# A change to a kernel

A Trainium2 kernel in Tile. Each change is traced through the code before it is run; then its result is given, and at the end why.

## The inputs

From the reference program:

~~~python
D_MODEL = 1024
BATCH = 1
SEQ = 2048
DEPTH = 1
DEC_BATCH = 1
DEC_SEQ = 32
PAST_LEN = 512
CHUNK = 64
N_GROUPS = 4
GROUP_WIDTH = D_MODEL // N_GROUPS
MIX_WIDTH = N_GROUPS * GROUP_WIDTH
CONV_WIDTH = 31
CONV_HIST = CONV_WIDTH - 1
RWKV_HEAD = 64
RWKV_HEADS = GROUP_WIDTH // RWKV_HEAD
DECAY_RANK = 32
AAA_RANK = 32
GATE_RANK = 64
POOL_WINDOWS = (2, 4, 8, 16)
POOL_GROUPS = len(POOL_WINDOWS)
POOL_CH = GROUP_WIDTH // POOL_GROUPS
POOL_HIST = max(POOL_WINDOWS) - 1
HEAD_DIM = 64
N_Q_HEADS = GROUP_WIDTH // HEAD_DIM
N_KV_HEADS = 2
GQA_GROUP = N_Q_HEADS // N_KV_HEADS
WINDOW = 128
WIN_CHUNKS = WINDOW // CHUNK
D_FF = -(-(8 * D_MODEL) // (3 * 256)) * 256
A_COLS = 2 * GROUP_WIDTH
B_COLS = 3 * GROUP_WIDTH + DECAY_RANK + AAA_RANK + GATE_RANK
C_COLS = GROUP_WIDTH
D_COLS = (N_Q_HEADS + 2 * N_KV_HEADS) * HEAD_DIM
IN_COLS = A_COLS + B_COLS + C_COLS + D_COLS
IN_SPLITS = (A_COLS, A_COLS + B_COLS, A_COLS + B_COLS + C_COLS)
RMS_EPS = 1e-6
LN_EPS = 1e-5
~~~

The reference program's inputs, by name, type and shape:

~~~text
x_prompt: float32 [1, 2048, 1024]
x_sample: float32 [1, 32, 1024]
cache_conv: float32 [1, 1, 30, 256]
state_rwkv: float32 [1, 1, 4, 64, 64]
state_rwkv_shift: float32 [1, 1, 896]
cache_pool: float32 [1, 1, 15, 256]
cache_k: float32 [1, 1, 128, 2, 64]
cache_v: float32 [1, 1, 128, 2, 64]
norm_mix_g: float32 [1, 1024]
w_in: float32 [1, 1024, 2176]
conv_w: float32 [1, 31, 256]
conv_b: float32 [1, 256]
conv_ln_g: float32 [1, 256]
conv_ln_b: float32 [1, 256]
rwkv_mu: float32 [1, 896]
rwkv_w0: float32 [1, 256]
rwkv_w2: float32 [1, 32, 256]
rwkv_a0: float32 [1, 256]
rwkv_a2: float32 [1, 32, 256]
rwkv_g2: float32 [1, 64, 256]
rwkv_k_k: float32 [1, 256]
rwkv_k_a: float32 [1, 256]
rwkv_r_k: float32 [1, 4, 64]
rwkv_gn_g: float32 [1, 256]
rwkv_gn_b: float32 [1, 256]
pool_w: float32 [1, 4, 64, 64]
pool_scale: float32 [1, 256]
attn_q_norm: float32 [1, 64]
attn_k_norm: float32 [1, 64]
attn_sinks: float32 [1, 4]
w_out: float32 [1, 1024, 1024]
norm_ffn_g: float32 [1, 1024]
ffn_w_gate: float32 [1, 1024, 2816]
ffn_w_up: float32 [1, 1024, 2816]
ffn_w_down: float32 [1, 2816, 1024]
~~~

## The kernel

This version passes the check below. Parts that the changes do not touch are left out, as marked.

~~~python
import math
from contextlib import ExitStack
import concourse.bass as bass
import concourse.tile as tile
from concourse import mybir
from concourse.masks import make_identity
F32 = mybir.dt.float32
F32R = mybir.dt.float32r
BF16 = mybir.dt.bfloat16
AF = mybir.ActivationFunctionType
ALU = mybir.AluOpType
AX = mybir.AxisListType
PSUM = bass.MemoryType.PSUM
DRAM = bass.MemoryType.DRAM
ADD, SUB, MUL, MAX = ALU.add, ALU.subtract, ALU.mult, ALU.max
RMS_EPS = 1e-6
LN_EPS = 1e-5
GN_EPS = 64e-5
NEG = -1e30
class Seg:
    def __init__(self, name, T, PT, L, col):
        self.name, self.T, self.PT, self.L, self.col = name, T, PT, L, col
        self.NT = T // PT
        self.CPT = PT // L
        self.NC = T // L
def layer(tc, ins, outs):
    nc = tc.nc
    V, S, G, TE = nc.vector, nc.scalar, nc.gpsimd, nc.tensor
    x_p, x_s = ins["x_prompt"][0], ins["x_sample"][0]
    SEQ, D = x_p.shape
    DS = x_s.shape[0]
    KT = D // 128
# ... lines 33 to 36 left out
    DFF = w_gate.shape[1]
    NF = DFF // 128
    TB = 256
    NB = SEQ // TB
    SB = 1 if NB > 1 else 0
    ctx = ExitStack()
    XRB = 6
    PWP = 3000
    RSD = 1
    EVP = 3000
    OFF = {'R': 1000, 'Y': 1000}
    NQ = "sb"
    NT_ = ("mm",)
    PB0 = 90000
    SD = nc.scalar
    LOV = ()
    RP = ""
    YB = 1
    WHB = 3
    YT = "rk"
    KH = 8
    KI = 8
    KO = 4
    ORD = "ARnNBSOPLCYD"
    AO = "qgc,gqc".split(",")
    ORDS = "ARnNBSOPLCYD,ARPDCLOY".split(",")
    RI = 1
    CB = 2
    AUB = 2
    M = V if 1 else G
    LV0 = [[int(y) for y in x] for x in "0,13".split(",")]
    HG = 2
    NFE = 2
    FNP = 1000
    SEP = 0
    T2 = "gg,gt,ktok,btok,vtok".split(",")
    LWT = "ee"
    DLY = dict(zip("RPCLO", (int(x) for x in "10001")))
    PG = "syk"
    GB = 2
    AB = 2
    BB = 1
    TRB = 2
    ZB = 1
    R1P = "at"
    SCP = "at"
    def mm3(out, ah, al, bh, bl, first, last, more=False):
        TE.matmul(out, ah, bh, start=first, stop=False, skip_group_check=more)
        TE.matmul(out, ah, bl, start=False, stop=False, skip_group_check=more)
        TE.matmul(out, al, bh, start=False, stop=last, skip_group_check=more)
    def mm2(out, ahl, bh, bl, first, last):
        TE.matmul(out, ahl, bh, start=first, stop=False)
        TE.matmul(out, ahl, bl, start=False, stop=last)
    def add2(acc, ps):
        V.tensor_tensor(acc, acc, ps[0:DS], op=ADD)
        V.tensor_tensor(acc, acc, ps[DS:2 * DS], op=ADD)
    dpool = ctx.enter_context(tc.tile_pool(name="dram", bufs=1, space=DRAM))
    x2d = dpool.tile([SEQ + DS, D], F32, name="x2d")
    cp = ctx.enter_context(tc.tile_pool(name="cp", bufs=1))
    ident = cp.tile([128, 128], F32, name="ident")
    make_identity(getattr(nc, "_nc", nc), ident)
    nhalf = cp.tile([128, 12], F32, name="nhalf")
    G.memset(nhalf, -0.5)
    def rsqrt(out, in_, scale, eps):
        n = in_.shape[-1]
        with tc.high_priority(offset=PWP):
            (V if RSD else G).tensor_scalar(out, in_, scale, eps, op0=MUL, op1=ADD)
            G.tensor_tensor(out, out, nhalf[: in_.shape[0], :n], op=ALU.pow)
    def norm_prep(psq, sts, xts, gbc, outs=None):
        n = len(xts)
        R = max(r for _, r in xts)
        for i, (xt, rows) in enumerate(xts):
# ... lines 109 to 114 left out
        for i, (xt, rows) in enumerate(xts):
            o = outs[i] if outs else xt
            V.scalar_tensor_tensor(o[:rows], xt[:rows], sts[:rows, 1, i:i + 1], gbc[:rows], op0=MUL, op1=MUL)
    def norm_tr(pst, xn, rows, hi, lo, cols):
        for g in range(KT // 4):
            ps = pst[g % len(pst)]([128, 4, 128], "xps")
            for j in range(4):
                k = 4 * g + j
                TE.transpose(ps[:, j, :rows], xn[:rows, k * 128:(k + 1) * 128], ident[:rows, :rows])
            h = hi[:, 4 * g:4 * g + 4, cols:cols + rows]
            with tc.high_priority(offset=EVP):
                S.activation(h, ps[:, :, :rows], AF.Copy)
                V.tensor_tensor(lo[:, 4 * g:4 * g + 4, cols:cols + rows], ps[:, :, :rows], h.bitcast(F32), op=SUB)
    p1 = ExitStack()
    c1 = p1.enter_context(tc.tile_pool(name="c1", bufs=1, side="left"))
    b3 = p1.enter_context(tc.tile_pool(name="b3", bufs=2, side="left"))
    p0 = ExitStack()
    pmm = p1.enter_context(tc.tile_pool(name="pmm", bufs=3, space=PSUM, side="left"))
    ppx = p1.enter_context(tc.tile_pool(name="ppx", bufs=8 - 3, space=PSUM, side="right"))
    b1 = p0.enter_context(tc.tile_pool(name="b1", bufs=1, side="right"))
    b2 = p0.enter_context(tc.tile_pool(name="b2", bufs=2, side="right"))
    b4 = p0.enter_context(tc.tile_pool(name="b4", bufs=1, side="right"))
    PSB = {"nx": 1, "rk": 2, "at": 2}
    def px(shape, name, tag="nx"):
        return ppx.tile(shape, F32, tag=tag, name=name, bufs=PSB[tag])
    def sbj(shape, name):
        return b2.tile(shape, BF16, tag="junk", name=name, bufs=1)
    PS = {"sb": sbj, "mm": lambda shape, name: pmm.tile(shape, F32, tag="mm", name=name)}
    for t_ in PSB:
        PS[t_] = lambda shape, name, t=t_: px(shape, name, t)
    gmix = cp.tile([128, D], F32, tag="gm", name="gmix")
    with tc.high_priority(offset=99000):
        nc.sync.dma_start(gmix, ins["norm_mix_g"].partition_broadcast(128).rearrange("p a d -> p (a d)"))
    rows = b2.tile([128, 2, TB], F32, tag="kt", name="rows", bufs=1)[:, 0, 0:128]
    spec = {}
    at = 0
    def vec(name, ap, n):
        nonlocal at
        SD.dma_start(rows[at:at + n], ap)
        spec[name] = (at, n)
        at += n
    def flat(name):
        t = ins[name]
        if len(t.shape) == 3:
            t = t.rearrange("o a b -> o (a b)")
        return t.rearrange("o (a p) -> (o a) p", p=128)
# ... lines 161 to 174 left out
    pv = c1.tile([128, at], F32, name="pv")
    V.tensor_copy(pv, pvp[:, :at])
    def P(name, j=0):
        a, n = spec[name]
        return pv[:, a + j:a + j + 1]
    def PR(name):
        a, n = spec[name]
        return pv[:, a:a + n]
    def derived(name, src, scale, add=0.0):
        n = spec[src][1]
        t = c1.tile([128, n], F32, name="d_" + name)
        V.tensor_scalar(t, PR(src), scale, add, op0=MUL, op1=ADD)
        return t
# ... lines 188 to 198 left out
    lw2 = c1.tile([128, 256], F32, name="lw2")
# ... lines 200 to 202 left out
    pw = c1.tile([128, 2, 128], F32, name="pw")
# ... lines 204 to 207 left out
    sinks = c1.tile([128, 4], F32, name="sinks")
    SD.dma_start(sinks, ins["attn_sinks"].partition_broadcast(128).rearrange("p a d -> p (a d)"))
    gkb = c1.tile([128, 64], F32, name="gkb")
    SD.dma_start(gkb, ins["attn_k_norm"].partition_broadcast(128).rearrange("p a d -> p (a d)"))
    bones = c1.tile([128, 128], F32, name="bones")
    M.memset(bones, 0.0)
    ind = c1.tile([128, 2, 4], F32, name="ind")
# ... lines 215 to 217 left out
        for hp in range(2):
            M.memset(ind[64 * e:64 * e + 64, hp, 2 * hp + e:2 * hp + e + 1], 1.0)
    half = c1.tile([128, 2], F32, name="half")
# ... lines 221 to 223 left out
    def tri_mask(name, blocks, L):
        t = c1.tile([blocks * L, 2 * L], F32, name=name)
        M.memset(t, 1.0)
        for c in range(blocks):
            for j, op in ((0, ALU.is_gt), (1, ALU.is_ge)):
                v = t[c * L:(c + 1) * L, j * L:(j + 1) * L]
                G.affine_select(v, v, pattern=[[1, L]], compare_op=op, fill=0.0, base=0, channel_multiplier=-1)
        return t
    amask = c1.tile([128, 4], F32, name="amask")
# ... lines 233 to 235 left out
    WINS = (2, 4, 8, 16)
    invw = c1.tile([128, 2], F32, name="invw")
    icnt = c1.tile([128, 2, 15], F32, name="icnt")
# ... lines 239 to 244 left out
    xpat = b2.tile([128, 8, 4, 8], F32, tag="t1", name="xpat", bufs=1)
# ... lines 246 to 250 left out
    xinit = c1.tile([128, 8, 32], F32, name="xinit")
# ... lines 252 to 254 left out
    for sg in (seg_p, seg_s):
        sg.mask = tri_mask("tri" + sg.name, sg.CPT, sg.L)
        n = sg.NC * (sg.L + 1)
        sg.d0 = c1.tile([128, n], F32, name="d0" + sg.name)
        M.memset(sg.d0, 1.0)
        M.memset(sg.d0.rearrange("p (a b) -> p a b", b=sg.L + 1)[:, :, 0:1], 0.0)
        sg.st = []
        for i in range(2):
            t = c1.tile([128, 2, 128], F32, name=f"st{sg.name}{i}")
            M.memset(t, 0.0)
            sg.st.append(t)
        sg.si = 0
    seg_p.z = c1.tile([128, 8, 128], F32, name="zbd")
    M.memset(seg_p.z, 0.0)
    if SEP:
        seg_s.z = c1.tile([DS, 8, DS], F32, name="zbds")
# ... lines 271 to 274 left out
    for i in range(CB):
        t = c1.tile([128, 4, 128], F32, name=f"cbd{i}")
        M.memset(t, 0.0)
        cbd.append(t)
    kt_s = c1.tile([128, 128 + DS], F32, name="kt_s")
    ck = b2.tile([128, 128], F32, tag="lnh", name="ck", bufs=1)
    SD.dma_start(ck, ins["cache_k"][0, 0].rearrange("t h d -> t (h d)"))
    vc_s = c1.tile([128, 2, 64], F32, name="vc_s")
    SD.dma_start(vc_s, ins["cache_v"][0, 0])
    ps = px([128, 128], "ckp")
# ... lines 285 to 288 left out
    sin = b2.tile([128, 2, 128], F32, tag="yo", name="sin", bufs=1)
# ... lines 290 to 293 left out
    ps = px([128, 2, 128], "sinp")
    for hp in range(2):
        TE.transpose(ps[:, hp, :], sin[:, hp, :], ident)
    V.tensor_copy(seg_s.st[0], ps)
    hist = b2.tile([32, 512], F32, tag="au", name="hist", bufs=AUB)
# ... lines 299 to 304 left out
    gb_s = c1.tile([128, 2, 30 + DS], F32, name="gb_s")
    uc_s = c1.tile([128, 2, 15 + DS], F32, name="uc_s")
    V.tensor_scalar(gb_s[:, :, 0:30], hps[:, 0, :, 0:30], 2.0, None, op0=MUL)
    V.tensor_copy(uc_s[:, :, 0:15], hps[:, 1, :, 0:15])
    carry = {s.name: c1.tile([128, 7], F32, name="carry" + s.name) for s in (seg_p, seg_s)}
    ktb = c1.tile([128, 128 + TB], F32, name="ktb")
    cuc = c1.tile([128, 2, 15], F32, name="cuc")
# ... lines 312 to 316 left out
    def load_unit(key, dma, n):
        parts = []
        if key in kept:
            while keep:
                nc.sync.dma_start(*keep.pop(0))
            for j in range(0, KT, 4):
                hl = b3.tile([128, 2, 4, 256], F32R, tag="whl", name="whl", bufs=WHB)
# ... lines 324 to 326 left out
        kept[key] = dpool.tile([KT // 4, 128, 2, 4, n], F32, name="wk_" + key)
        dv = LV0[nun[0]] if nun[0] < len(LV0) else LOV
        nun[0] += 1
        for j in range(0, KT, 4):
            hl = b3.tile([128, 2, 4, 256], F32R, tag="whl", name="whl", bufs=WHB)
            for i in range(4):
                raw = b3.tile([128, 256], F32, tag="xr", name="wraw", bufs=XRB)
# ... lines 334 to 342 left out
        return lambda k, w: (parts[k // 4][:, 0, k % 4, w], parts[k // 4][:, 1, k % 4, w])
    def load_win(c0, n):
        return load_unit(f"i{c0}", lambda r, k: nc.sync.dma_start(r[:, :n], w_in[k * 128:k * 128 + 128, c0:c0 + n]), n)
    ysx = c1.tile([128, 8, 2 * DS], F32R, name="ysx")
    ys_s = {m: (ysx[:, 2 * i:2 * i + 2, :DS], ysx[:, 2 * i:2 * i + 2, DS:]) for i, m in enumerate("abcd")}
    res_s = {}
    def yy(sg, ys):
        return ys_s if sg is seg_s else ys
    def rs(sg, res):
        return res_s if sg is seg_s else res["p"]
    def at_block(sg, b, o):
        return sg is seg_p or b == min(SB + DLY[o], NB - 1)
    def sgs(b, o):
        return [sg for sg in (seg_p, seg_s) if at_block(sg, b, o)]
    def segs(b):
        return [seg_p, seg_s] if b == SB else [seg_p]
    def norm_load(b):
        out = []
        for sg in segs(b):
            xts = []
            for i in range(sg.NT):
                xt = b1.tile([128, D], F32, tag="xt", name="xt", bufs=2)
# ... lines 365 to 367 left out
            st = b2.tile([128, 4, 2], F32, tag="xst", name="xst")
# ... lines 369 to 371 left out
    def norm(b, xn):
        xh = b1.tile([128, KT, TB + DS], F32R, tag="xh", name="xh")
        xl = b1.tile([128, KT, TB + DS], F32R, tag="xl", name="xl")
        for sg, xts in zip(segs(b), xn):
            for i, (xt, rows) in enumerate(xts):
                norm_tr([PS[x] for x in NT_], xt, rows, xh, xl, sg.col + i * 128)
        return xh, xl
    def transposed(b, xh, xl, res, c0, nm, evac):
        W = TB + DS if b == SB else TB
        wt = load_win(c0, nm * 128)
        pss = {}
        for k0 in range(0, KT, KH):
            for m in range(nm):
                if k0 == 0:
                    pss[m] = pmm.tile([128, 512], F32, tag="mm", name="pj")
# ... lines 387 to 393 left out
    def proj_b(b, xh, xl):
        res = {}
        for sg in segs(b):
            n = sg.name
            pool = b1 if sg is seg_s else b2
            rk = b1.tile([128, 4, sg.T], F32, tag="rk" + n, name="rk" + n, bufs=1)
            vv = b1.tile([128, 2, sg.T], F32, tag="vv" + n, name="vv" + n, bufs=2 if sg is seg_p else 1)
            la = b1.tile([128, 1, sg.T], F32, tag="la" + n, name="la" + n, bufs=1)
# ... lines 402 to 409 left out
        def ev_b(j0):
            def f(sg, r, m, ps):
                j = j0 + m
                u = b2.tile([128, sg.T + 1], F32, tag="u" + sg.name, name="u", bufs=2)
                cr = carry[sg.name][:, j:j + 1]
                S.activation(u[:, 1:], ps, AF.Copy)
                V.tensor_copy(u[:, 0:1], cr)
                x1 = r["rk"][:, j, :] if j < 4 else r["vv"][:, j - 4, :] if j < 6 else r["la"][:, 0, :]
                S.activation(x1, ps, AF.Copy, scale=omu[:, j:j + 1])
                V.scalar_tensor_tensor(x1, u[:, 0:sg.T], P("mu", j), x1, op0=MUL, op1=ADD)
                V.tensor_copy(cr, u[:, sg.T:sg.T + 1])
            return f
# ... lines 422 to 425 left out
    def proj(b, res, xh, xl):
        for sg in segs(b):
# ... lines 428 to 430 left out
            else:
                gb = b2.tile([128, 2, 30 + sg.T], F32, tag="gb" + n, name="gb" + n)
                uc = b2.tile([128, 2, 15 + sg.T], F32, tag="uc" + n, name="uc" + n, bufs=1)
            qkv = [b1.tile([128, 512], F32, tag="qkv", name="qkv" + n, bufs=2) for _ in range(sg.NT)]
# ... lines 435 to 444 left out
        def qkv_half(half_, c0):
            wt = load_win(c0, 256)
            pss = {}
            for k0, sg, i in ((k0, sg, i) for k0 in range(0, KT, KI) for sg in segs(b) for i in range(sg.NT)):
                if k0 == 0:
                    pss[sg.name, i] = pmm.tile([128, 512], F32, tag="mm", name="pjd")
# ... lines 451 to 457 left out
        def ev_gate(sg, r, m, ps):
            S.activation(r["gb"][:, m, 30:], ps, AF.Tanh, scale=0.5)
        def ev_val(sg, r, m, ps):
            V.scalar_tensor_tensor(r["gb"][:, m, 30:], r["gb"][:, m, 30:], 1.0, ps, op0=ADD, op1=MUL)
        def ev_c(sg, r, m, ps):
            S.activation(r["uc"][:, m, 15:], ps, AF.Copy)
            if sg is seg_p:
                V.tensor_copy(cuc[:, m], r["uc"][:, m, sg.T:])
# ... lines 466 to 475 left out
    def split_out(y, sg, yh, yl, j, src):
        h = yh[:, j, 0:sg.T]
        S.activation(h, src, AF.Copy)
        (G if "s" in PG else V).tensor_tensor(yl[:, j, 0:sg.T], src, h.bitcast(F32), op=SUB)
    def conv(sg, r, yh, yl):
        n, T = sg.name, sg.T
        gb = r["gb"]
        acc = b2.tile([128, 2, T], F32, tag="pa", name="acc" + n, bufs=3)
        for c in range(2):
            if sg is seg_s:
                for t in range(0, T, 16):
                    pr = b2.tile([128, 16, 31], F32, tag="pa", name="cpr", bufs=3)
# ... lines 488 to 496 left out
        flat = b2.tile([128, 512], F32, tag="lnh", name="lnh" + n, bufs=1)
        hh = flat[:, 0:2 * T].rearrange("p (c t) -> p c t", c=2)
        yn = flat.rearrange("p (i c) -> p i c", i=2)
        th = b2.tile([128, 2, T], F32, tag="pa", name="lnt" + n, bufs=3)
        PT, NT = sg.PT, sg.NT
        pa = px([128, NT, 256], "lna")
        st = b2.tile([128, 4, NT], F32, tag="lnst", name="lnst")
        bn = b2.tile([128, NT, 6], F32, tag="lnbn", name="lnbn")
# ... lines 505 to 520 left out
        V.scalar_tensor_tensor(hh, th, 1.0, hh, op0=ADD, op1=MUL)
        for c in range(2):
            split_out(None, sg, yh, yl, c, hh[:, c, :])
    def pool(sg, r, yh, yl, first):
        n, T = sg.name, sg.T
        uc = r["uc"]
        N = T + 15
        s1 = b2.tile([128, 2, N], F32, tag="pa", name="s1" + n, bufs=3)
        s2 = b2.tile([128, 2, N], F32, tag="pa", name="s2" + n, bufs=3)
        d = b2.tile([128, 2, T], F32, tag="pa", name="pd" + n, bufs=3)
# ... lines 531 to 540 left out
        ps = px([128, 2, T], "pps")
# ... lines 542 to 546 left out
    def attn_prep(sg, b, r):
        PT, NT = sg.PT, sg.NT
        samp = sg is seg_s
        st = b4.tile([128, 2, NT, 6], F32, tag="ast" + sg.name, name="ast", bufs=1)
        qns = []
        for i in range(NT):
            qkv = r["qkv"][i]
            qn = b4.tile([128, 8, 64], F32, tag="aqn", name="aqn", bufs=2)
# ... lines 555 to 559 left out
        for i, qn in enumerate(qns):
# ... lines 561 to 567 left out
            if last:
                ko = b4.tile([128, 2, 64], F32, tag="aqt", name="ko", bufs=1)
# ... lines 570 to 573 left out
            if not samp:
                vt = b4.tile([128, 128], F32, tag="avt", name="avt", bufs=3)
# ... lines 576 to 578 left out
    def attn(sg, b, i, r, yh, yl):
        n, PT = sg.name, sg.PT
        samp = sg is seg_s
        qkv, qn = r["qkv"][i], r["qns"][i]
        gi = b * seg_p.NT + i
        st = b4.tile([128, 12], F32, tag="ast2", name="ast2", bufs=1)
        tp = px([128, 3, 128], "atp", "at")
        for g in range(2):
            TE.transpose(tp[:, g, :PT], qn[:PT, 2 * g:2 * g + 2, :].rearrange("p h d -> p (h d)"), ident[:PT, :PT])
        TE.transpose(tp[:, 2, :PT], qn[:PT, 4:6, :].rearrange("p h d -> p (h d)"), ident[:PT, :PT])
        qt = b4.tile([128, 2, 128], F32, tag="aqt", name="aqt", bufs=1)
        S.activation(qt[:, :, :PT], tp[:, 0:2, :PT], AF.Copy, scale=gq8[:, 0:1])
        if samp:
            ktr, k0, c0, NK = kt_s, 128, 0, 128 + PT
        else:
            if i == 0:
                if gi:
                    S.activation(ktb[:, 0:128], ktb[:, TB:TB + 128], AF.Copy)
            ktr, k0 = ktb, 128 + i * 128
            c0 = k0 - 128 if gi else k0
            NK = k0 + 128 - c0
        V.tensor_scalar(ktr[:, k0:k0 + PT], tp[:, 2, :PT], P("gk"), None, op0=MUL)
        pr = b4.tile([128, 4, 256], F32, tag="apr", name="apr", bufs=1)
        for kv in range(2):
            sp = px([128, 2, 256], "asp", "at")
            o = slice(64 * kv, 64 * kv + 64)
            for g in range(2):
                TE.matmul(sp[:PT, g, :NK], qt[o, g, :PT], ktr[o, c0:c0 + NK], start=True, stop=True)
            if samp:
                V.tensor_copy(pr[:PT, 2 * kv:2 * kv + 2, :NK], sp[:PT, :, :NK])
            else:
                V.tensor_tensor(pr[:PT, 2 * kv:2 * kv + 2, :NK].rearrange("p g (a k) -> p g a k", k=64),
                                sp[:PT, :, :NK].rearrange("p g (a k) -> p g a k", k=64),
                                amask[:, 4 - NK // 64:].unsqueeze(1).unsqueeze(3).to_broadcast([128, 2, NK // 64, 64]), op=ADD)
        V.tensor_reduce(st[:PT, 0:4], pr[:PT, :, :NK], axis=AX.X, op=MAX)
        V.tensor_tensor(st[:PT, 0:4], st[:PT, 0:4], sinks[:PT], op=MAX)
        V.tensor_tensor(st[:PT, 4:8], sinks[:PT], st[:PT, 0:4], op=SUB)
        V.tensor_scalar(st[:PT, 0:4], st[:PT, 0:4], -1.0, None, op0=MUL)
        sm = b4.tile([128, 8], F32, tag="asm", name="asm", bufs=1)
        S.activation(sm[:PT, 4:8], st[:PT, 4:8], AF.Exp)
        for h in range(4):
            S.activation(pr[:PT, h, :NK], pr[:PT, h, :NK], AF.Exp, bias=st[:PT, h:h + 1], accum_out=sm[:PT, h:h + 1])
        V.tensor_tensor(st[:PT, 8:12], sm[:PT, 0:4], sm[:PT, 4:8], op=ADD)
        V.reciprocal(st[:PT, 8:12], st[:PT, 8:12])
        for h in range(4):
            S.activation(pr[:PT, h, :NK], pr[:PT, h, :NK], AF.Copy, scale=st[:PT, 8 + h:9 + h])
        if samp:
            vcur = qkv
            parts = [(0, 128, lambda kv: vc_s[:, kv, :]), (128, PT, lambda kv: vcur[:PT, 384 + 64 * kv:448 + 64 * kv])]
        else:
            vt = r["vts"][i]
            parts = [(NK - 128, 128, lambda kv: vt[:, 64 * kv:64 * kv + 64])]
            if NK == 256:
                vp = vprev[0]
                parts = [(0, 128, lambda kv: vp[:, 64 * kv:64 * kv + 64])] + parts
            vprev[0] = vt
        ot = px([128, 2, 128], "aot", "at")
        for kv in range(2):
            tpp = px([128, 2, 2, 128], "aptp", "at")
            pt = b4.tile([128, 2, 2, 128], F32, tag="apt", name="apt", bufs=1)
            for j, (k0, kn, vf) in enumerate(parts):
                for g in range(2):
                    TE.transpose(tpp[:kn, j, g, :PT], pr[:PT, 2 * kv + g, k0:k0 + kn], ident[:PT, :PT])
                S.activation(pt[:kn, j, :, :PT], tpp[:kn, j, :, :PT], AF.Copy)
            for j, (k0, kn, vf) in enumerate(parts):
                TE.matmul(ot[64 * kv:64 * kv + 64, :, :PT], vf(kv), pt[:kn, j, :, :PT], start=j == 0, stop=j == len(parts) - 1)
        cs = slice(i * 128, i * 128 + PT)
        h = yh[:, :, cs]
        S.activation(h, ot[:, :, :PT], AF.Copy)
        V.tensor_tensor(yl[:, :, cs], ot[:, :, :PT], h.bitcast(F32), op=SUB)
    def rtile(sg, shape, tag, bufs=1):
        if sg is seg_s and SEP and tag in ("ar", "bt", "kt", "tr", "kr", "gate", "bonus", "yo"):
            tag, bufs = tag + "s", 1
        return b2.tile(shape, F32, tag=tag, name=tag + sg.name, bufs=bufs)
    def rwkv_prep(sg, r):
        n, T, L, NC, PT = sg.name, sg.T, sg.L, sg.NC, sg.PT
        rk, vv, la = r["rk"], r["vv"], r["la"][:, 0, :]
        def tl(shape, tag, bufs=1):
            return rtile(sg, shape, tag, bufs)
        lat = la
        S.activation(lat[0:32], la[0:32], AF.Tanh)
        S.activation(lat[64:128], la[64:128], AF.Tanh, scale=0.5)
        V.tensor_scalar(lat[64:128], lat[64:128], 0.5, 0.5, op0=MUL, op1=ADD)
        lw = tl([128, 2, NC, L + 1], LWT)
        G.memset(lw[:, :, :, 0:1], 0.0)
        tw, ta, gate = tl([128, 2, T], "t1"), tl([128, 2, T], "t3"), tl([128, 2, T], "gate", GB)
        for nm, o in (("pw", slice(0, 32)), ("pa", slice(32, 64)), ("pg", slice(64, 128))):
            ps = px([128, 2, T], nm, R1P)
            for hp in range(2):
                TE.matmul(ps[:, hp, :], lw2[o, hp * 128:hp * 128 + 128], lat[o], start=True, stop=True)
            if nm == "pg":
                S.activation(gate, ps, AF.Copy)
                continue
            for hp in range(2):
                S.activation((tw if nm == "pw" else ta)[:, hp, :], ps[:, hp, :], AF.Tanh, scale=0.5,
                             bias=(hw0 if nm == "pw" else ha0)[:, hp:hp + 1])
        e2 = 0.5 * math.exp(-0.5)
        V.tensor_scalar(lw[:, :, :, 1:], tw.rearrange("p a (c l) -> p a c l", l=L), -e2, -e2, op0=MUL, op1=ADD)
        cb = tl([128, 2, NC, L + 1], "t2")
        for hp in range(2):
# ... lines 679 to 686 left out
        S.activation(ex, cmv, AF.Exp)
        S.activation(ei, cmv, AF.Exp, scale=-1.0)
        sq = tl([128, 2, T], "t2")
        kmod = tl([128, 2, T], "t4")
        ar = tl([128, 2, 2, T], "ar", AB)
        bt = tl([128, 2, T], "bt", BB)
        kt = tl([128, 2, T], "kt", BB)
        def ch(t):
            return t.rearrange("p (c l) -> p c l", l=L)
        for hp in range(2):
# ... lines 697 to 704 left out
        for hp in range(2):
            (G if "t" in PG else V).tensor_tensor(ch(kt[:, hp, :]), ch(kmod[:, hp, :]), ei[:, hp, :, 1:], op=MUL)
            V.scalar_tensor_tensor(kmod[:, hp, :], rk[:, hp, :], P("rk", hp), kmod[:, hp, :], op0=MUL, op1=MUL)
        pbn = px([128, 2, T], "pbn", R1P)
        for hp in range(2):
            TE.matmul(pbn[:, hp, :], bones, kmod[:, hp, :], start=True, stop=True)
        bonus = tl([128, 2, T], "bonus", GB)
        V.tensor_tensor(bonus, pbn, vv, op=MUL)
# ... lines 713 to 774 left out
        r.update(ar=ar, bt=bt, kt=kt, trs=trs, krs=krs, z=z, n2=n2, dd=dd, e0=e0, gate=gate, bonus=bonus)
    def rwkv(sg, b, r, last):
        n, T, L, NC, PT = sg.name, sg.T, sg.L, sg.NC, sg.PT
        ar, bt, kt, trs, krs, z, n2, dd, e0, gate, bonus, vv = (r[k] for k in (
            "ar", "bt", "kt", "trs", "krs", "z", "n2", "dd", "e0", "gate", "bonus", "vv"))
        def tl(shape, tag, bufs=1):
            return rtile(sg, shape, tag, bufs)
        sc_ = sg.st[sg.si]
        s0 = sg.st[1 - sg.si]
        for hp in range(2):
            V.tensor_scalar(s0[:, hp, :], sc_[:, hp, :], e0[:, hp:hp + 1], None, op0=MUL)
        sg.si = 1 - sg.si
        yo = tl([128, 2, T], "yo")
        yns = []
        vs = [None] * sg.NT
        def scan(i):
            tr, kr, kk_, bk_, vt, gg, gt = vs[i]
            wp = px([128, 2, 128], "wp", "rk")
            ww = tl([128, 4, 64], "ww")
            yp = px([128, 2, 128], "yp", "rk")
            for c in range(sg.CPT):
                g = i * sg.CPT + c
                o = slice(c * L, (c + 1) * L)
                s0 = sg.st[sg.si]
                s1 = sg.st[1 - sg.si]
                sg.si = 1 - sg.si
                sd = tl([128, 2, 128], "sd")
                for hp in range(2):
                    TE.matmul(wp[o, hp, :], gt[:, hp, o], s0[:, hp, :], start=True, stop=True)
                    S.activation(sd[:, hp, :], s0[:, hp, :], AF.Copy, scale=dd[:, hp, g:g + 1])
                V.tensor_tensor(ww[o], wp[o].rearrange("p a (e v) -> p (a e) v", v=64), gg[o, 1], op=ADD)
                pp_ = px([128, 2, 64], "pp", "rk")
                for hp in range(2):
                    for src, rhs, st, sp in ((bk_, ww, True, False), (kk_, vt, False, True)):
                        for e in range(2):
                            TE.matmul(pp_[64 * e:64 * e + 64, hp, :], src[o, 2 * hp + e, :], rhs[o, 2 * hp + e, :], start=st, stop=sp)
                for hp in range(2):
                    for e in range(2):
                        q = slice(64 * e, 64 * e + 64)
                        V.scalar_tensor_tensor(s1[q, hp, q], pp_[q, hp, :], dd[q, hp, g:g + 1], sd[q, hp, q], op0=MUL, op1=ADD)
                for hp in range(2):
                    TE.matmul(yp[o, hp, :], ar[:, hp, 1, g * L:(g + 1) * L], s0[:, hp, :], start=True, stop=False)
                    for e in range(2):
                        h = 2 * hp + e
                        w = slice(64 * e, 64 * e + 64)
                        TE.matmul(yp[o, hp, w], tr[o, h, L:2 * L], ww[o, h, :], start=False, stop=False)
                        TE.matmul(yp[o, hp, w], kr[o, hp, e, L:2 * L], vt[o, h, :], start=False, stop=e == 1)
            st = tl([128, 4, 8], "gst", 2)
            rs = tl([128, 8], "grs", 2)
            yn = tl([128, 4, 64], "gyn", 2)
            yv = yp[:PT].rearrange("p a (e v) -> p (a e) v", v=64)
            for h in range(4):
                V.bn_stats(st[:PT, h, 0:6], yv[:, h, :])
                V.bn_aggr(st[:PT, h, 6:8], st[:PT, h, 0:6])
            rsqrt(rs[:PT, 0:4], st[:PT, :, 7], 1.0, GN_EPS)
            V.scalar_tensor_tensor(rs[:PT, 4:8], st[:PT, :, 6], -1.0, rs[:PT, 0:4], op0=MUL, op1=MUL)
            for h in range(4):
                S.activation(yn[:PT, h, :], yv[:, h, :], AF.Identity, scale=rs[:PT, h:h + 1], bias=rs[:PT, 4 + h:5 + h])
            yns.append(yn)
        def local(i):
            tok = slice(i * PT, (i + 1) * PT)
            tr, kr = trs[i], krs[i]
            ta_ = px([128, 2, 256], "tka", "rk")
            for hp in range(2):
                w = slice(128 * hp, 128 * hp + 128)
                TE.transpose(ta_[:PT, 0, w], ar[:, hp, 0, tok], ident)
                TE.transpose(ta_[:PT, 1, w], kt[:, hp, tok], ident)
            au = tl([128, 2, 4, 64], "au", AUB)
# ... lines 843 to 897 left out
        if last:
            fin = sg.st[sg.si]
            so, sh = (rwkv_s, shift_s) if sg is seg_s else (rwkv_p, shift_p)
            fp = px([128, 2, 128], "fp", "rk")
            for hp in range(2):
                TE.transpose(fp[:, hp, :], fin[:, hp, :], ident)
            fs = tl([128, 2, 128], "sd")
            V.tensor_copy(fs, fp)
# ... lines 906 to 908 left out
            state_out(carry[n], 7, 1.0, sh[0].rearrange("o (a p) -> (o a) p", p=128))
        return yns, gate, bonus, yo
    def rwkv_out(sg, yns, gate, bonus, yo, yh, yl):
        PT = sg.PT
        for i, yn in enumerate(yns):
            yt = px([128, 2, 128], "yt", YT)
            for hp in range(2):
                TE.transpose(yt[:, hp, :PT], yn[:PT, 2 * hp:2 * hp + 2, :].rearrange("p a b -> p (a b)"), ident[:PT, :PT])
            for hp in range(2):
                S.activation(yo[:, hp, i * PT:(i + 1) * PT], yt[:, hp, :PT], AF.Identity, scale=P("gng", hp), bias=P("gnb", hp))
        (G if "y" in PG else V).tensor_tensor(yo, yo, bonus, op=ADD)
        (G if "y" in PG else V).tensor_tensor(yo, yo, gate, op=MUL)
        for hp in range(2):
            split_out(None, sg, yh, yl, hp, yo[:, hp, :])
    def state_out(src, m, scale, dst):
        ps = px([128, 128], "sto")
        TE.transpose(ps[:m, :], src, ident)
        t = b3.tile([32, 128], F32, tag="sto", name="sto", bufs=1)
        V.tensor_scalar(t[:m], ps[:m], scale, None, op0=MUL)
        nc.sync.dma_start(dst, t[:m])
    def y_tiles():
        ys = {}
        for m in "abcd":
            yh = b3.tile([128, 2, TB], F32R, tag="yh" + m, name="yh" + m, bufs=YB if m == "b" else 1)
            yl = b3.tile([128, 2, TB], F32R, tag="yl" + m, name="yl" + m, bufs=YB if m == "b" else 1)
            ys[m] = (yh, yl)
        return ys
    def is_last(sg, b):
        return sg is seg_s or b == NB - 1
    def mix_b(b, res, ys):
        with tc.high_priority(offset=int(RP)) if RP else ExitStack():
            outs_ = []
            for sg in sgs(b, "R"):
                if outs_:
                    mix_y(outs_, ys)
                    if not SEP:
                        rwkv_prep(sg, rs(sg, res))
                outs_ = [(sg, rwkv(sg, b, rs(sg, res), is_last(sg, b)))]
        return outs_
    def mix_y(outs_, ys):
        for sg, o in outs_:
            rwkv_out(sg, *o, *yy(sg, ys)["b"])
    def mix_p(b, res):
        for sg in sgs(b, "P"):
            r = rs(sg, res)
            attn_prep(sg, b, r)
            if is_last(sg, b):
                co, po = (conv_s, pool_s) if sg is seg_s else (conv_p, pool_p)
                for c in range(2):
                    w = slice(c * 128, c * 128 + 128)
                    state_out(r["gb"][:, c, sg.T:sg.T + 30], 30, 0.5, co[0, 0][:, w])
                    state_out(r["uc"][:, c, sg.T:sg.T + 15], 15, 1.0, po[0, 0][:, w])
    def mix_d(b, res, ys):
        for sg in sgs(b, "P"):
            for i in range(sg.NT):
                attn(sg, b, i, rs(sg, res), *yy(sg, ys)["d"])
    def mix_a(b, res, ys):
        for sg in sgs(b, "C"):
            conv(sg, rs(sg, res), *yy(sg, ys)["a"])
    def mix_c(b, res, ys):
        for sg in sgs(b, "L"):
            r = rs(sg, res)
            pool(sg, r, *yy(sg, ys)["c"], sg is seg_p and b == 0)
    def out_proj(b, ys):
        for q in range(D // 256):
            cw = slice(q * 256, q * 256 + 256)
            def dma(raw, k):
                if k < 6:
                    nc.sync.dma_start(raw, w_out[k * 128:k * 128 + 128, cw])
                    return
                for kv in range(2):
                    r = 768 + 128 * kv + 64 * (k - 6)
                    nc.sync.dma_start(raw[64 * kv:64 * kv + 64], w_out[r:r + 64, cw])
            wt = load_unit(f"o{q}", dma, 256)
            pss = {}
            for k0, sg, i in ((k0, sg, i) for k0 in range(0, KT, KO) for sg in sgs(b, "O") for i in range(sg.NT)):
                PT = sg.PT
                if k0 == 0:
                    src = x_s if sg is seg_s else x_p[b * TB + i * 128:b * TB + i * 128 + 128]
                    xr = b3.tile([128, 256], F32, tag="xr", name="xr", bufs=XRB)
                    nc.sync.dma_start(xr[:PT], src[:, cw])
                    pss[sg.name, i] = pmm.tile([128, 512], F32, tag="mm", name="po"), xr
# ... lines 991 to 1006 left out
    with tc.high_priority(offset=100000):
        xhl = norm(0, norm_load(0))
    with tc.high_priority(offset=PB0):
        res = proj_b(0, *xhl)
        for sg in sgs(0, "R") if SEP else [seg_p]:
# ... lines 1012 to 1045 left out
    TT, NP = SEQ + DS, NF // 2
    WN = 10
    act_d = dpool.tile([NF, 128, TT], F32, name="act_d")
    NB2, XSB = 3, 2
    HM = -(-TT // (16 * NB2)) * 8
    FB = [(r, min(2 * HM, TT - r)) for r in range(0, TT, 2 * HM)]
    p2 = ExitStack()
    def pool2(name, side, to=p2):
        return to.enter_context(tc.tile_pool(name="p2" + name, reuse_waits="tile", bufs=1, side=side))
# ... lines 1055 to 1057 left out
    gcol = cp.tile([128, KT], F32, name="gcol")
    nc.sync.dma_start(gcol, ins["norm_ffn_g"].rearrange("o (k p) -> p (o k)", p=128))
    def ffn_x(r0, n, bank):
        xT = fx.tile([128, 2 * NF * 128], F32, tag="xT", name="xT")[:, :KT * 2 * HM].rearrange("p (k t) -> p k t", k=KT)
        for c in range(0, n, 128):
            m = min(128, n - c)
            xs = fx.tile([128, D], F32, tag="xs", name="xs", bufs=XSB)
            st = fx.tile([128, 4], F32, tag="xst", name="xst", bufs=2)
            junk = fx.tile([128, D], BF16, tag="fjunk", name="fjunk")
# ... lines 1067 to 1077 left out
        H = n // 2
        q = {"b11": xT[:, 0:4, 0:H], "b21": xT[:, 4:8, 0:H], "b12": xT[:, 0:4, H:2 * H], "b22": xT[:, 4:8, H:2 * H]}
        ft = fx.tile([128, 3, 4, HM], F32, tag="ft", name="ft")
        for j, nm in enumerate(("t1", "t2", "t4")):
# ... lines 1082 to 1088 left out
    XOPS = ("b11", "t2", "t3", "t1", "b21", "t4", "b22")
    WOPS = ("a11", "s2", "s3", "s1", "a12", "a22", "s4")
    def ffn_ops(q, H):
        o = {}
        for nm in XOPS:
            hi = fo.tile([128, 4, HM], F32R, tag="h" + nm, name="xh")
            lo = fo.tile([128, 4, HM], F32R, tag="l" + nm, name="xl")
            for k in (slice(0, 2), slice(2, 4)):
                S.activation(hi[:, k, :H], q[nm][:, k], AF.Copy)
                V.tensor_tensor(lo[:, k, :H], q[nm][:, k], hi[:, k, :H].bitcast(F32), op=SUB)
            o[nm] = hi, lo
        return o
    def ffn_w(wsrc, g):
        q = {}
        for nm, kh, fc in (("a11", 0, 0), ("a21", 0, 1), ("a22", 1, 1), ("a12", 1, 0)):
            q[nm] = fr.tile([128, 4, 128], F32, tag="wf", name="wf", bufs=WN)
            c = (2 * g + fc) * 128
            nc.sync.dma_start(q[nm], wsrc[kh * 512:kh * 512 + 512, c:c + 128].rearrange("(k p) c -> p k c", p=128))
        for nm in ("s1", "s2", "s4"):
            q[nm] = fr.tile([128, 4, 128], F32, tag="wf", name="wf", bufs=WN)
# ... lines 1109 to 1114 left out
        for nm in WOPS:
            hi = fw.tile([128, 4, 128], F32R, tag="wh", name="wh", bufs=WN)
            lo = fw.tile([128, 4, 128], F32R, tag="wl", name="wl", bufs=WN - 1)
# ... lines 1118 to 1121 left out
    def products(wo, xo, H):
        def prod(ps, i, first):
            (wh, wl), (xh, xl) = wo[WOPS[i]], xo[XOPS[i]]
            for k in range(4):
                mm3(ps[:, :H], wh[:, k, :], wl[:, k, :], xh[:, k, :H], xl[:, k, :H], first and k == 0, k == 3, not first)
        def ps():
            return pgu.tile([128, 512], F32, tag="gu", name="gu")
        def tmp(tag):
            return fs.tile([128, HM], F32, tag=tag, name=tag, bufs=2)
# ... lines 1131 to 1133 left out
        with tc.high_priority(offset=EVP):
            S.activation(p1[:, :H], a[:, :H], AF.Copy)
        prod(b, 1, True)
        with tc.high_priority(offset=EVP):
            V.tensor_tensor(u2[:, :H], p1[:, :H], b[:, :H], op=ADD)
        prod(c, 2, True)
        with tc.high_priority(offset=EVP):
            V.tensor_tensor(u3[:, :H], u2[:, :H], c[:, :H], op=ADD)
        prod(e, 3, True)
        with tc.high_priority(offset=EVP):
# ... lines 1144 to 1148 left out
    def ffn_pair(r0, n, g, xo, H):
        sil = {}
        at = {fc: fs.tile([128, 2 * HM], F32, tag="act", name="act", bufs=3) for fc in (0, 1)}
        for wsrc in (w_gate, w_up):
            a, u2, c22, c, e = products(ffn_w(wsrc, g), xo, H)
            with tc.high_priority(offset=EVP):
# ... lines 1155 to 1167 left out
                for fc, ps in ((1, c), (0, e)):
                    u = fs.tile([128, HM], F32, tag="u4", name="u4", bufs=2)
# ... lines 1170 to 1175 left out
    def bank0():
        banks[0] += 1
        return px([128, 4, 128], "xps", ("at", "rk")[banks[0] % 2])
# ... lines 1179 to 1182 left out
    pgu = p2.enter_context(tc.tile_pool(name="pgu", reuse_waits="tile", bufs=7, space=PSUM, side="right"))
    pnr = p2.enter_context(tc.tile_pool(name="pnr", reuse_waits="tile", bufs=1, space=PSUM, side="left"))
    for i, (r0, n) in enumerate(FB):
        H = n // 2
# ... lines 1187 to 1189 left out
        for g in range(NP):
            if g == NP - 2 and i + 1 < len(FB):
                with tc.high_priority(offset=FNP):
                    xT = ffn_x(*FB[i + 1], lambda: pnr.tile([128, 4, 128], F32, tag="nr", name="xps"))
# ... lines 1194 to 1196 left out
    HB = 5
    d1 = p3.enter_context(tc.tile_pool(name="d1", reuse_waits="tile", bufs=1, side="left"))
    d2 = p3.enter_context(tc.tile_pool(name="d2", reuse_waits="tile", bufs=1, side="right"))
    pdn = p3.enter_context(tc.tile_pool(name="pdn", reuse_waits="tile", bufs=4, space=PSUM, side="left"))
    def down_w(f, w):
        raw = d1.tile([128, 512], F32, tag="draw", name="draw", bufs=4)
        nc.sync.dma_start(raw, w_down[f * 128:(f + 1) * 128, w])
        hl = d1.tile([128, 2, 512], F32R, tag="dw", name="dw", bufs=NF + HB)
        S.activation(hl[:, 0], raw, AF.Copy)
        (G if f % 5 in (1, 3) else V).tensor_tensor(hl[:, 1], raw, hl[:, 0].bitcast(F32), op=SUB)
        return hl[:, 0], hl[:, 1]
    for hf in range(D // 512):
        w = slice(hf * 512, hf * 512 + 512)
        with tc.high_priority(offset=FNP):
            dws = [down_w(f, w) for f in range(NF)]
        for t in range(TT // 128 + 1):
            n = min(128, TT - t * 128)
            e = t % 2
            af = d2.tile([128, NF, 128], F32, tag="af", name="af") if e else fx.tile(
                [128, 3 * 4 * HM], F32, tag="ft", name="af")[:, :NF * 128].rearrange("p (f t) -> p f t", f=NF)
            nc.sync.dma_start(af[:, :, :n], act_d[:, :, t * 128:t * 128 + n].rearrange("f p c -> p f c"))
            hl = (d2 if e else fx).tile([128, 2 * NF * 128], F32R, tag="ahl" if e else "xT", name="ah")
# ... lines 1219 to 1224 left out
            xr = d2.tile([128, 512], F32, tag="xr", name="xr", bufs=2)
            nc.sync.dma_start(xr[:n], x2d[t * 128:t * 128 + n, w])
            ps = pdn.tile([128, 512], F32, tag="ps", name="dn")
# ... lines 1228 to 1241 left out
_INS = ['x_prompt', 'x_sample', 'cache_conv', 'state_rwkv', 'state_rwkv_shift', 'cache_pool', 'cache_k', 'cache_v',
# ... lines 1243 to 1245 left out
def out_shapes(inputs):
    xp, xs = inputs['x_prompt'].shape, inputs['x_sample'].shape
    res = [xp, xs]
    for s in ((1, 1, 30, 256), (1, 1, 4, 64, 64), (1, 1, 896), (1, 1, 15, 256), (1, 1, 128, 2, 64), (1, 1, 128, 2, 64)):
        res += [s, s]
    return res
def kernel(**inputs):
# ... lines 1253 to 1259 left out
    for name in _INS:
        a = _np.ascontiguousarray(inputs[name])
        arrays[f"in_{name}_dram"] = a
        ins[name] = nc.dram_tensor(f"in_{name}_dram", a.shape, _mybir.dt.from_np(a.dtype), kind="ExternalInput").ap()
    shapes = out_shapes(inputs)
    for i, shape in enumerate(shapes):
        outs.append(nc.dram_tensor(f"out_{i}_dram", shape, F32, kind="ExternalOutput").ap())
# ... lines 1267 to 1271 left out
~~~

## The check

Each version is built for the chip and then run in the instruction-level simulator with its race detector on. The run must end, and the outputs must be finite and agree with the reference within bounds. A version can fail by a data race, a semaphore race, a deadlock, NaN or inf, wrong values, a read of memory that it has not written, or a refusal by the build. The simulator fills memory that was never written with NaN and refuses most reads of bytes that still belong to an earlier tile. Tile gives a tile its slot at its first write; tiles of one tag take their slots in the order in which the code first writes them, while other ready work may be reordered; a deadlock over slots is found when the kernel is built. The race detector takes semaphore waits and drains, with what follows from them, as order. Queue order serves between TensorE's matmuls and transposes, except in the row-tile case below; on another engine it does not order a compute instruction's write after an earlier compute instruction's read, whatever the distance. It also counts as data races, when nothing orders them, two engines on one PSUM bank and 32-partition quadrant, reads included; two matmuls from different row tiles of one tiling mode into one bank and quadrant; and two Pool instructions in which different Q7 cores both read or both write the same 16 partitions, the cores being counted from each operand's start partition. A wait on an engine's compute instruction covers its earlier compute instructions. Most reads of SBUF or PSUM bytes last written under another tensor's name are refused, padding included.

## Change 1, to the kernel above

~~~diff
--- before.py
+++ after.py
@@ -40,7 +40,7 @@
     NB = SEQ // TB
     SB = 1 if NB > 1 else 0
     ctx = ExitStack()
-    XRB = 6
+    XRB = 4
     PWP = 3000
     RSD = 1
     EVP = 3000
@@ -599,11 +599,13 @@
             NK = k0 + 128 - c0
         V.tensor_scalar(ktr[:, k0:k0 + PT], tp[:, 2, :PT], P("gk"), None, op0=MUL)
         pr = b4.tile([128, 4, 256], F32, tag="apr", name="apr", bufs=1)
+        sps = [px([128, 2, 256], "asp", "at") for _ in range(2)]
+        for g in range(2):
+            for kv in range(2):
+                o = slice(64 * kv, 64 * kv + 64)
+                TE.matmul(sps[kv][:PT, g, :NK], qt[o, g, :PT], ktr[o, c0:c0 + NK], start=True, stop=True)
         for kv in range(2):
-            sp = px([128, 2, 256], "asp", "at")
-            o = slice(64 * kv, 64 * kv + 64)
-            for g in range(2):
-                TE.matmul(sp[:PT, g, :NK], qt[o, g, :PT], ktr[o, c0:c0 + NK], start=True, stop=True)
+            sp = sps[kv]
             if samp:
                 V.tensor_copy(pr[:PT, 2 * kv:2 * kv + 2, :NK], sp[:PT, :, :NK])
             else:
@@ -632,16 +634,19 @@
                 vp = vprev[0]
                 parts = [(0, 128, lambda kv: vp[:, 64 * kv:64 * kv + 64])] + parts
             vprev[0] = vt
-        ot = px([128, 2, 128], "aot", "at")
+        pts = []
         for kv in range(2):
             tpp = px([128, 2, 2, 128], "aptp", "at")
-            pt = b4.tile([128, 2, 2, 128], F32, tag="apt", name="apt", bufs=1)
+            pt = b4.tile([128, 2, 2, 128], F32, tag="apt", name="apt", bufs=2)
+            pts.append(pt)
             for j, (k0, kn, vf) in enumerate(parts):
                 for g in range(2):
                     TE.transpose(tpp[:kn, j, g, :PT], pr[:PT, 2 * kv + g, k0:k0 + kn], ident[:PT, :PT])
                 S.activation(pt[:kn, j, :, :PT], tpp[:kn, j, :, :PT], AF.Copy)
-            for j, (k0, kn, vf) in enumerate(parts):
-                TE.matmul(ot[64 * kv:64 * kv + 64, :, :PT], vf(kv), pt[:kn, j, :, :PT], start=j == 0, stop=j == len(parts) - 1)
+        ot = px([128, 2, 128], "aot", "at")
+        for j, (k0, kn, vf) in enumerate(parts):
+            for kv in range(2):
+                TE.matmul(ot[64 * kv:64 * kv + 64, :, :PT], vf(kv), pts[kv][:kn, j, :, :PT], start=j == 0, stop=j == len(parts) - 1)
         cs = slice(i * 128, i * 128 + PT)
         h = yh[:, :, cs]
         S.activation(h, ot[:, :, :PT], AF.Copy)
@@ -662,10 +667,12 @@
         lw = tl([128, 2, NC, L + 1], LWT)
         G.memset(lw[:, :, :, 0:1], 0.0)
         tw, ta, gate = tl([128, 2, T], "t1"), tl([128, 2, T], "t3"), tl([128, 2, T], "gate", GB)
-        for nm, o in (("pw", slice(0, 32)), ("pa", slice(32, 64)), ("pg", slice(64, 128))):
-            ps = px([128, 2, T], nm, R1P)
-            for hp in range(2):
+        low = {nm: (px([128, 2, T], nm, t), o) for nm, t, o in (
+            ("pw", R1P, slice(0, 32)), ("pa", R1P, slice(32, 64)), ("pg", "nx", slice(64, 128)))}
+        for hp in range(2):
+            for ps, o in low.values():
                 TE.matmul(ps[:, hp, :], lw2[o, hp * 128:hp * 128 + 128], lat[o], start=True, stop=True)
+        for nm, (ps, o) in low.items():
             if nm == "pg":
                 S.activation(gate, ps, AF.Copy)
                 continue
@@ -801,6 +808,9 @@
                 sd = tl([128, 2, 128], "sd")
                 for hp in range(2):
                     TE.matmul(wp[o, hp, :], gt[:, hp, o], s0[:, hp, :], start=True, stop=True)
+                    if sg.CPT == 2:
+                        hy = 1 - c if hp == 0 else c
+                        TE.matmul(yp[64 * hy:64 * hy + 64, c, :], ar[:, hy, 1, g * L:(g + 1) * L], s0[:, hy, :], start=True, stop=False)
                     S.activation(sd[:, hp, :], s0[:, hp, :], AF.Copy, scale=dd[:, hp, g:g + 1])
                 V.tensor_tensor(ww[o], wp[o].rearrange("p a (e v) -> p (a e) v", v=64), gg[o, 1], op=ADD)
                 pp_ = px([128, 2, 64], "pp", "rk")
@@ -812,6 +822,14 @@
                     for e in range(2):
                         q = slice(64 * e, 64 * e + 64)
                         V.scalar_tensor_tensor(s1[q, hp, q], pp_[q, hp, :], dd[q, hp, g:g + 1], sd[q, hp, q], op0=MUL, op1=ADD)
+                if sg.CPT == 2:
+                    for x, y, q in ((kr, vt, 1), (tr, ww, 0)):
+                        for e in range(2):
+                            for hp in range(2):
+                                h = 2 * hp + e
+                                lhs = x[o, hp, e, L:2 * L] if q else x[o, h, L:2 * L]
+                                TE.matmul(yp[64 * hp:64 * hp + 64, c, 64 * e:64 * e + 64], lhs, y[o, h, :], start=False, stop=not q and e == 1)
+                    continue
                 for hp in range(2):
                     TE.matmul(yp[o, hp, :], ar[:, hp, 1, g * L:(g + 1) * L], s0[:, hp, :], start=True, stop=False)
                     for e in range(2):
@@ -912,6 +930,13 @@
         PT = sg.PT
         for i, yn in enumerate(yns):
             yt = px([128, 2, 128], "yt", YT)
+            if sg.CPT == 2:
+                for c in range(2):
+                    TE.transpose(yt[:, c, :], yn[:, 2 * c:2 * c + 2, :].rearrange("p a b -> p (a b)"), ident)
+                for hp in range(2):
+                    S.activation(yo[:, hp, i * PT:(i + 1) * PT].rearrange("p (c l) -> p c l", c=2), yt[:, :, 64 * hp:64 * hp + 64],
+                                 AF.Identity, scale=P("gng", hp), bias=P("gnb", hp))
+                continue
             for hp in range(2):
                 TE.transpose(yt[:, hp, :PT], yn[:PT, 2 * hp:2 * hp + 2, :].rearrange("p a b -> p (a b)"), ident[:PT, :PT])
             for hp in range(2):
~~~

### Trace

1. The diff, in order.
   - `XRB` goes from 6 to 4: tag "xr" in `b3`, 1 KiB per slot.
   - `attn` scores: both "asp" tiles (tag "at") are requested first, and the matmuls run g outer, kv inner.
   - `attn` values: `apt` gets 2 slots, "aot" is first written after both "aptp" tiles, and the loop runs j outer, kv inner.
   - `rwkv_prep`: the "pg" product moves to tag "nx", and the three products interleave.
   - `scan`: for `CPT == 2` the `yp` start matmuls move up beside those of `wp`. `yp` is laid out with hp on partitions and c on columns, and the old tail is skipped by `continue`.
   - `rwkv_out`: for `CPT == 2` the transposes and the evacuation follow the new layout.

2. `XRB`. Does a unit need more than 4 live "xr" tiles? Part of `load_unit` and `out_proj` is left out. In the printed lines a `raw` holds one 256-column piece, and `out_proj` keeps one `xr` per (sg, i): two prompt tiles plus at most one sample tile, so 3. That fits 4. On space, "xr" gives back 2 × 1024 bytes and the second `apt` slot takes 2·2·128·4 = 2048 bytes, so the net is zero.

3. Scores. "at" has 2 slots. Before this point `tp` holds one, and its readers are `S.activation(qt...)` and the `V.tensor_scalar` into `ktr`. `sps[0]` takes the other slot. `sps[1]` takes `tp`'s slot once those two reads are done, and neither read needs the scores. K is 64, with row tiles at 0 and 64, and each row tile writes its own bank (`sps[kv]`). The row-tile rule is therefore kept. Every matmul is a group of its own, so a second `start=True` clears only bits that no one still needs.

4. Values. First writes on "at" are tpp0, tpp1, `ot`. tpp0 is free after its `S.activation` copies into `pts[0]`, so `ot` gets a slot. Both `pt` tiles are live until the matmuls, and `apt` has 2. In `ot`, kv selects partitions 0–63 or 64–127. The Trainium skill's PSUM page says a start clears bits per bank and quadrant, so the kv = 1 start leaves the open kv = 0 group alone. The regions of `pts` that are read (`:kn, j, :, :PT`) are exactly those copied.

5. `rwkv_prep`. "pw" and "pa" take the two "at" banks and "pg" the one "nx" bank. Rows 0–31, 32–63 and 64–127 write three different banks. All three are evacuated by the loop that follows, with no other "nx" or "at" tile between. Nothing fails here.

6. `scan`, layout. For c = 0, `hy` is 1 then 0; for c = 1 it is 0 then 1. Both halves are started for each c. `yp[64*hp + l, c, 64*e + v]` receives `ar`·`s0`, `kr`·`vt` and `tr`·`ww`, so `yv` rows become (hp, l) and index 2c+e. `bn_stats` still covers one head and one token. In `rwkv_out` the transpose gives `yt[64e+v, c, 64hp+l]`, and the activation writes `yo[:, hp, i*PT + 64c + l]` with "gng" and "gnb" of hp. The values agree with the old layout.

7. `scan`, row tiles. Can `tr` of c = 0 (rows 0–63) and `kr` of c = 1 (rows 64–127) meet in one bank and quadrant? They now do share `yp`'s bank and quadrants, where previously c selected the partitions. Between them in code stand K = 128 matmuls of c = 1, and the chain wp → `ww` → pp. Whether `kr` of c = 1 may be issued ahead of pp is left to the scheduler, so this is a possible race and not a certain one.

8. `scan`, slots. "wp", "yp" and "pp" all use tag "rk", and `PSB = {"nx": 1, "rk": 2, "at": 2}` with `bufs=PSB[tag]` gives two banks. Do three tiles ever have to be live at once?
   - Old order, c = 0: `wp` is written (slot 0), pp0 (slot 1). pp0 is read by the four V ops into `s1` and freed, then `yp` takes slot 1.
   - Old order, c = 1: `wp[64:128]` is written and read by the V op into `ww`, its last access, which frees slot 0. pp1 takes slot 0. Two slots suffice.
   - New order, c = 0: `wp` is written (slot 0). In the same hp loop the `yp` start is written (slot 1). Then pp0's first matmul needs a slot.

9. Who could free a slot for pp0? `wp` is still needed by the c = 1 matmul `TE.matmul(wp[o, hp, :], gt[:, hp, o], s0...)` and the following `ww`. That `s0` is the `s1` which c = 0 computes from pp0. `yp` is needed through c = 1 and then by `bn_stats`, which also comes after pp0. So pp0 waits for `wp` or `yp` to be released, and both releases wait for pp0. First writes of one tag keep code order, so pp0 cannot be taken before `yp`. The smaller [128, 2, 64] shape does not help, since a PSUM tile is padded to a bank.

10. Is the branch reached? The lines building `seg_p` are left out. However, `attn` uses 128-token tiles for it, and both the branch's 64-row slices and `CHUNK = 64` fit L = 64, so CPT = 2. The sample segment is 32 tokens long and would keep the old path. The lines of `rwkv` around the calls of `scan` are left out too, but the cycle lies wholly inside one printed call.

11. Weighing. The slot cycle on "rk" arises at the first prompt tile's first chunk under every schedule, and it is found when the kernel is built. The row-tile meeting of step 7 would only matter in a run, which is not reached. The attention, low-rank and output hunks hold up. The forecast is a deadlock over the two "rk" slots; the remaining doubt is the unseen definition of `seg_p`.

Verdict before the run: it deadlocks (chance of passing: 5 in 100).

### Result

The version deadlocked.

~~~text
DeadlockException: Deadlock detected!
Tile pp_1482 (needed by I-1483, InstMatmult from kernel.py::820) is waiting for a slot of tag 'rk' of pool 'ppx' (bufs=2); all of that tag's slots are held by wp_1471, yp_1473.
Tile qkvs_2445 (needed by I-2527, InstActivation from kernel.py::457) is waiting for a slot of tag 'qkv' of pool 'b1' (bufs=2); all of that tag's slots are held by qkvp_2441, qkvp_2442.
Tile sc0_2086 (needed by I-2088, InstMatmult from kernel.py::745) is waiting for a slot of tag 'at' of pool 'ppx' (bufs=2); all of that tag's slots are held by sc0_2058, sc1_2059.
Tile trp_2076 (needed by I-2078, InstTensorScalarPtr from kernel.py::751) is waiting for a slot of tag 'tr' of pool 'b2' (bufs=2); all of that tag's slots are held by trp_796, trp_824.
Tile aqn_3919 (needed by I-3920, InstActivation from kernel.py::555) is waiting for a slot of tag 'aqn' (without tag= or offset=, a tile's tag is its name) of pool 'b4' (bufs=2); all of that tag's slots are held by aqn_2182, aqn_2185.
Tile avt_3933 (needed by I-3934, InstActivation from kernel.py::576) is waiting for a slot of tag 'avt' (without tag= or offset=, a tile's tag is its name) of pool 'b4' (bufs=3); all of that tag's slots are held by avt_2192, avt_2196, avt_3929.
Tile xt_6697 (needed by I-6698, InstDMACopy from kernel.py::366) is waiting for a slot of tag 'xt' (without tag= or offset=, a tile's tag is its name) of pool 'b1' (bufs=2); all of that tag's slots are held by xt_5155, xt_5157.
Tile sto_3947 (needed by I-3948, InstMatmult from kernel.py::950) is waiting for a slot of tag 'nx' of pool 'ppx' (bufs=1); all of that tag's slots are held by pg_3347.
Tile gatep_3344 (needed by I-3358, InstActivation from kernel.py::677) is waiting for a slot of tag 'gate' of pool 'b2' (bufs=2); all of that tag's slots are held by gatep_1993, gatep_713.
[cut]
~~~

## Trying a fix

Steps 8 and 9 found it: `pp_1482` (line 820) needs an "rk" slot while `wp_1471` and `yp_1473` hold both. A repair needs a third bank during `scan`; "nx" supplies it and keeps the hoist. Step 7's race remains: `kr` does not wait for `ww`, so `tr` goes first.

~~~diff
--- before.py
+++ after.py
@@ -799,5 +799,5 @@
             wp = px([128, 2, 128], "wp", "rk")
             ww = tl([128, 4, 64], "ww")
-            yp = px([128, 2, 128], "yp", "rk")
+            yp = px([128, 2, 128], "yp", "nx")
             for c in range(sg.CPT):
                 g = i * sg.CPT + c
@@ -824,10 +824,10 @@
                         V.scalar_tensor_tensor(s1[q, hp, q], pp_[q, hp, :], dd[q, hp, g:g + 1], sd[q, hp, q], op0=MUL, op1=ADD)
                 if sg.CPT == 2:
-                    for x, y, q in ((kr, vt, 1), (tr, ww, 0)):
+                    for x, y, q in ((tr, ww, 0), (kr, vt, 1)):
                         for e in range(2):
                             for hp in range(2):
                                 h = 2 * hp + e
                                 lhs = x[o, hp, e, L:2 * L] if q else x[o, h, L:2 * L]
-                                TE.matmul(yp[64 * hp:64 * hp + 64, c, 64 * e:64 * e + 64], lhs, y[o, h, :], start=False, stop=not q and e == 1)
+                                TE.matmul(yp[64 * hp:64 * hp + 64, c, 64 * e:64 * e + 64], lhs, y[o, h, :], start=False, stop=q == 1 and e == 1)
                     continue
                 for hp in range(2):
~~~

`wp` and `pp` fit the two "rk" slots, and `yp` alone holds "nx", which nothing printed in `scan` requests; the bank total stays eight. At c = 1 `tr` waits for `ww`, hence for `wp` and the matmuls queued before it, and `kr` follows on the same region. A risk remains: a left-out "nx" tile spanning `scan`. Passing looks more likely than not. Chance of passing: 66 in 100.

The patched version failed with a data race.

~~~text
PsumBankConflict: PSUM bank conflict (core 0): PE WRITE(yp_1552) and the earlier PE WRITE(yp_1552) both use PSUM bank 3, partitions 0-31, and nothing orders them: the earlier instruction is PE instruction #540 and engine PE is only synchronized with PE instructions through #525. PSUM collision: two Tensor Engine matmuls from different row tiles (stationary operands at SBUF partitions 0 and 64, tiling mode 64x64) write the same PSUM bank quadrant (partitions 0-63 and 0-63) without ordering. The PE array runs different row tiles of one tiling mode concurrently; on trn2 this is NRT error 1004 (PSUM_COLLISION) at 4 or more fp32 columns per matmul and silently wrong sums at 1-2 columns. Order the two with a semaphore wait, or put them on different banks. (neuron-cc's scheduler fences such pairs, in a pass concourse does not run; Tile serializes the accesses to each PSUM bank.)
[cut]
~~~

### A second try, on top of the first

The slot deadlock is gone; the order given to `tr` and `kr` fell short, and step 7's race shows. Two `yp_1552` writes from row tiles 0 and 64 meet in bank 3, yet PE is synchronized only through #525 while the earlier write is #540. The c = 1 wait through `ww` covers only what precedes `wp` in the queue. The c = 0 tail also needs its `yp` start, likely delayed by "nx" traffic, so it can be queued after `wp` of c = 1 and escape that wait. The change's layout set this off: previously c selected the output partitions. A repair must separate the two chunks by bank: one `yp` per c, on "nx" and "at", each fed by one row tile. The four `yv` heads then read the tile of `h // 2`; the sample keeps one tile.

~~~diff
--- before.py
+++ after.py
@@ -799,5 +799,5 @@
             wp = px([128, 2, 128], "wp", "rk")
             ww = tl([128, 4, 64], "ww")
-            yp = px([128, 2, 128], "yp", "nx")
+            yps = [px([128, 2, 128], "yp", t) for t in ("nx", "at")[:sg.CPT]]
             for c in range(sg.CPT):
                 g = i * sg.CPT + c
@@ -806,4 +806,5 @@
                 s1 = sg.st[1 - sg.si]
                 sg.si = 1 - sg.si
+                yp = yps[c]
                 sd = tl([128, 2, 128], "sd")
                 for hp in range(2):
@@ -841,12 +842,12 @@
             rs = tl([128, 8], "grs", 2)
             yn = tl([128, 4, 64], "gyn", 2)
-            yv = yp[:PT].rearrange("p a (e v) -> p (a e) v", v=64)
+            yv = [yps[h // 2 % sg.CPT][:PT].rearrange("p a (e v) -> p (a e) v", v=64)[:, h, :] for h in range(4)]
             for h in range(4):
-                V.bn_stats(st[:PT, h, 0:6], yv[:, h, :])
+                V.bn_stats(st[:PT, h, 0:6], yv[h])
                 V.bn_aggr(st[:PT, h, 6:8], st[:PT, h, 0:6])
             rsqrt(rs[:PT, 0:4], st[:PT, :, 7], 1.0, GN_EPS)
             V.scalar_tensor_tensor(rs[:PT, 4:8], st[:PT, :, 6], -1.0, rs[:PT, 0:4], op0=MUL, op1=MUL)
             for h in range(4):
-                S.activation(yn[:PT, h, :], yv[:, h, :], AF.Identity, scale=rs[:PT, h:h + 1], bias=rs[:PT, 4 + h:5 + h])
+                S.activation(yn[:PT, h, :], yv[h], AF.Identity, scale=rs[:PT, h:h + 1], bias=rs[:PT, 4 + h:5 + h])
             yns.append(yn)
         def local(i):
~~~

Rows 0 to 63 now write only the first bank and rows 64 to 127 only the second, so no order between the chunks is needed. The c = 1 start can no longer clear bits of the c = 0 groups either. No bank is added, and the printed `scan` asks for nothing else on "nx" or "at". A left-out tile of those tags live across `scan` could deadlock, and the message was cut, so another race may be hidden. Passing is likelier than not. Chance of passing: 77 in 100.

The patched version passed the check.

The run confirms that one `yp` bank per chunk removes the row-tile race without bringing the deadlock back; the patched version was not run on a chip. It cures both faults for the check. "A repair needs a third bank" is false: first writing `yp` after the reads of `pp_` fits two. "A repair must separate the two chunks by bank" is too strong as well: the message also allows a semaphore wait between the two writes, and the old layout kept them in different quadrants. Nor do rows 0 to 63 alone write the first bank: the `yp` start of each chunk has K = 128 and reads all the rows. Only the K = 64 matmuls of `tr` and `kr` are split by row tile, and they are the ones in the 64x64 tiling mode that the message names. The patch takes an "nx" and an "at" bank during `scan`. It also keeps `tr` ahead of `kr`, which the race no longer requires. The "nx" delay stays a guess.

## Why change 1 failed

The rule of the check: a tile takes its slot at its first write and holds it until its last access. These lines were protected before the change because `yp` was first written after the V ops had read `pp_`, and the `pp_` of c = 1 took the slot of `wp` once `ww` was formed.

The runs showed a second fault. The Trainium skill's PSUM page says that matmuls from different row tiles of one tiling mode must not write one bank and quadrant at the same time, and queue order does not serve there. Before the change, c selected the output partitions, so the two chunks wrote different quadrants of `yp`.

On a chip. The build stops while the instructions are being ordered, so no program exists and nothing reaches a chip.

The trace in hindsight. The forecast was right. Steps 8 and 9 decided it. Step 10 had to infer `seg_p`'s chunk count, since the lines that build it are left out; the error at the `pp_` matmul, with `yp` already holding a slot, settles that the branch ran. Step 7's doubt about row tiles sharing `yp`'s bank was well placed: once the deadlock was gone, the run of the first try met such a race between the two chunks, though with `tr` and `kr` swapped, and the message does not name the two matmuls. The patched version gives each chunk its own `yp` bank, so the two chunks no longer meet.

To carry over. When a change moves a tile's first write ahead of another tile of the same tag, count the tiles live at that point against `bufs`, and check whether the last use of every holder depends on the tile that waits. When it also changes which partitions or banks a matmul writes, check that different row tiles of one tiling mode still write different banks or quadrants, or that a wait orders them.
